# A change to a kernel

A Trainium2 kernel in raw Bass. Each change is traced through the code before it is run; then its result is given, and at the end why.

## The inputs

From the reference program:

~~~python
D_MODEL = 2048
BATCH = 1
SEQ = 256
DEPTH = 1
GRID_W = 64
CTX_LEN = 256
D_MIX = D_MODEL
HEAD_DIM = 128
D_ATTN = D_MIX // 2
N_Q_HEADS = D_ATTN // HEAD_DIM
N_KV_HEADS = 2
Q_PER_KV = N_Q_HEADS // N_KV_HEADS
D_KV = N_KV_HEADS * HEAD_DIM
WINDOW = 128
BLOCK = 128
D_GMLP = D_MIX // 4
N_GMLP_HEADS = D_GMLP // HEAD_DIM
GMLP_CHUNK = 128
D_CONV = D_MIX - D_ATTN - D_GMLP
CONV_WIDTH = 31
Q_END = D_ATTN
K_END = Q_END + D_KV
V_END = K_END + D_KV
G_END = V_END + 2 * D_GMLP
D_IN = G_END + 2 * D_CONV
N_EXPERTS = 16
N_EXPERT_GROUPS = 4
EXPERTS_PER_GROUP = N_EXPERTS // N_EXPERT_GROUPS
TOP_K = 2
D_EXPERT = 1024
ROPE_THETA = 10000.0
EPS = 1e-6
NEG_INF = -1e30
kernel_name = 'hybrid_parallel_heads_dit_block'
_drawn_inputs = setup_inputs
def setup_inputs(seed: int = 0) -> dict:
    key = jax.random.key(seed)
    ks = jax.random.split(key, 26)
    f32 = jnp.float32
    D = D_MODEL
    def nrm(k, shape, s):
        return jax.random.normal(k, shape, f32) * s
    return {
        'x': nrm(ks[0], (BATCH, SEQ, D), 1.0),
        'c': nrm(ks[1], (BATCH, D), 1.0),
        'ctx': nrm(ks[2], (BATCH, CTX_LEN, D), 1.0),
        'c_ctx': nrm(ks[3], (D,), 1.0),
        'w_mod': nrm(ks[4], (DEPTH, D, 6 * D), 0.5 * D ** -0.5),
        'b_mod': nrm(ks[5], (DEPTH, 6 * D), 0.02),
        'norm_mix_g': 1.0 + nrm(ks[6], (DEPTH, D), 0.02),
        'norm_ffn_g': 1.0 + nrm(ks[7], (DEPTH, D), 0.02),
        'w_in': nrm(ks[8], (DEPTH, D, D_IN), D ** -0.5),
        'w_out': nrm(ks[9], (DEPTH, D_MIX, D), D_MIX ** -0.5),
        'q_norm_g': 1.0 + nrm(ks[10], (DEPTH, HEAD_DIM), 0.02),
        'k_norm_g': 1.0 + nrm(ks[11], (DEPTH, HEAD_DIM), 0.02),
        'attn_sink': nrm(ks[12], (DEPTH, N_Q_HEADS), 0.5),
        'gmlp_ln_g': 1.0 + nrm(ks[13], (DEPTH, D_GMLP), 0.02),
        'gmlp_ln_b': nrm(ks[14], (DEPTH, D_GMLP), 0.02),
        'gmlp_w_s': nrm(ks[15], (DEPTH, N_GMLP_HEADS, GMLP_CHUNK, GMLP_CHUNK), GMLP_CHUNK ** -0.5),
        'gmlp_b_s': 1.0 + nrm(ks[16], (DEPTH, N_GMLP_HEADS, GMLP_CHUNK), 0.02),
        'conv_w': nrm(ks[17], (DEPTH, CONV_WIDTH, D_CONV), CONV_WIDTH ** -0.5),
        'conv_b': nrm(ks[18], (DEPTH, D_CONV), 0.02),
        'conv_ln_g': 1.0 + nrm(ks[19], (DEPTH, D_CONV), 0.02),
        'conv_ln_b': nrm(ks[20], (DEPTH, D_CONV), 0.02),
        'w_router': nrm(ks[21], (D, N_EXPERTS), D ** -0.5),
        'router_bias': nrm(ks[22], (N_EXPERTS,), 0.01),
        'w_gate': nrm(ks[23], (DEPTH, N_EXPERTS, D, D_EXPERT), D ** -0.5),
        'w_up': nrm(ks[24], (DEPTH, N_EXPERTS, D, D_EXPERT), D ** -0.5),
        'w_down': nrm(ks[25], (DEPTH, N_EXPERTS, D_EXPERT, D), D_EXPERT ** -0.5),
    }
def setup_inputs(seed=0):
    import zlib
    import numpy as np
    out = dict(_drawn_inputs(seed))
    spreads = {}
    factors = {'norm_mix_g': 5.218,
     'q_norm_g': 24.207,
     'k_norm_g': 25.789,
     'attn_sink': 8.0,
     'gmlp_ln_g': 33.024,
     'gmlp_ln_b': 34.322,
     'gmlp_b_s': 32.171,
     'conv_b': 64.0,
     'conv_ln_g': 200.0,
     'conv_ln_b': 64.0,
     'norm_ffn_g': 8.0,
     'router_bias': 7.804}
    for name, (base, spread) in spreads.items():
        noise = np.random.default_rng([zlib.crc32(name.encode()), seed]).standard_normal(out[name].shape)
        drawn = base * np.exp(spread * noise) if base else spread * noise
        out[name] = __import__('jax').numpy.asarray(drawn.astype(out[name].dtype))
    for name, factor in factors.items():
        out[name] = (out[name] * factor).astype(out[name].dtype)
    return out
~~~

## The kernel

This version passes the check below. Parts that the changes do not touch are left out, as marked.

~~~python
from contextlib import ExitStack
import numpy as np
import concourse.bass as bass
from concourse import mybir
F32 = mybir.dt.float32
I32 = mybir.dt.int32
ALU = mybir.AluOpType
ACT = mybir.ActivationFunctionType
AX = mybir.AxisListType
P = 128
D = 2048
KT = D // P
SEQ = 256
TT = SEQ // P
# ... lines 15 to 24 left out
SLOTS = 8
PRE_SLOTS = 6
HALF = D // 2
HALF_SLOTS = 4
CH = 2048
BASE, REST = 32, 64
BLK = BASE + REST
NBLK = -(-SEQ // BLK)
CAND = NBLK * NE
JOBS = NE + (2 * SEQ - NE) // BLK + 1
NUMBERS = 3 * JOBS
JCH = 24
OUT_PIECES = [(0, 0, 1024), (0, 1024, 2048), (1, 0, 1024), (1, 1024, 1536), (1, 1536, 2048)]
JPAIR = JCH // 2
FIRST_EXPERT = NE - 1
# ... lines 40 to 53 stand in the diff
    halves = {2: 0, 5: 1}
    hpos = 0
    for g in range(KV_, 7):
        for c in range(4):
            busy = (g, c) >= (Q1_, 3) and hpos < NH
            seq += [("win", g, 4 * c + i) for i in range(3)]
            if busy:
                seq.append(("head", hpos, 1))
            seq.append(("win", g, 4 * c + 3))
            if g == KV_:
                seq += [("gate", 3 * c + i) for i in range(3)]
            elif g == Q1_ and c < 2:
                seq += [("gate", 12 + 2 * c + i) for i in range(2)]
            seq += after.get((g, c), [])
            if busy:
                seq.append(("head", hpos, 2))
                hpos += 1
            if (g, c) >= (Q1_, 2) and hpos < NH:
# ... lines 72 to 85 stand in the diff
            ("route", 1)]
    for k in range(KT):
        seq.append(("first", k))
        if k in (7, 11):
            seq.append(("route", 2 if k == 7 else 3))
        if k == 9:
            seq.append(("kind",))
    return seq
SCHEDULE = make_schedule()
CHUNK_STEPS = [s for s in SCHEDULE if s[0] in ("mod", "wout", "gate") or (s[0] == "win" and s[2] % 4 == 0)]
NPRE = len(CHUNK_STEPS)
NUMBER = {s: n for n, s in enumerate(CHUNK_STEPS)}
def constants():
# ... lines 99 to 112 left out
    t = {
        "ident": p == c,
# ... lines 115 to 148 left out
CONST_AT, ALL_COLS, _ = constants()
CONST_COLS = CONST_AT["cos"][0]
def build(nc, x, ctx, params, consts, b_half, b_gate, w_mix, w_half, w_gmod, w_in, w_out, w_gate, w_up, w_down, out):
    with ExitStack() as stack:
        def sb(name, shape, dt=F32):
            return stack.enter_context(nc.sbuf_tensor(name, shape, dt))
        def sem(name):
            return stack.enter_context(nc.semaphore(name))
        ring = sb("ring", [P, SLOTS, CH])
        const = sb("const", [P, CONST_COLS])
        late = sb("late", [P, CH + PARAMS])
        rope_heads, param = late[:, 0:CH], late[:, CH:]
        big = sb("big", [P, 2 * TT * D + KT * 2 * SEQ + P])
        tokens = big[:, 0:2 * TT * D].rearrange("p (t d) -> p t d", t=2 * TT)
        nT_all = big[:, 2 * TT * D:]
        early = sb("early", [P, 2, D])
# ... lines 165 to 169 left out
        modcol = sb("modcol", [P, 5, KT, 2])
# ... lines 171 to 175 left out
        ss = sb("ss", [P, 8])
# ... lines 177 to 186 left out
        rope = rope_heads[:, 0:1024].rearrange("p (i t d) -> p i t d", i=4, t=TT)
        heads = rope_heads[:, 1024:2048]
        def k_(name):
            at, n = CONST_AT[name]
            if at >= CONST_COLS:
                return heads[:, at - CONST_COLS:at - CONST_COLS + n]
            return const[:, at:at + n]
# ... lines 194 to 196 left out
        ident, ones = k_("ident"), k_("ones")
# ... lines 198 to 203 left out
        mixT = tokens[:, TT:2 * TT, :].rearrange("p a d -> p (a d)").rearrange("p (k t) -> p k t", k=KT)
        nT = nT_all[:, 0:KT * 2 * SEQ].rearrange("p (k t) -> p k t", k=KT)
        hrT = nT_all[:, TT * D:2 * TT * D].rearrange("p (k t) -> p k t", k=KT)
# ... lines 207 to 211 left out
        xg_second = part(big, TT * D, KT * BLK).rearrange("p (k s) -> p k s", k=KT)
# ... lines 213 to 230 left out
        MORE = 2 * TT * D + TT * D + P
        job_pairs = [ring[:, i:i + 2, :].rearrange("p s n -> p (s n)") for i in (6, 0, 2, 4)]
        job_pairs += [big[:, MORE:MORE + 2 * CH], late[:, 0:2 * CH]]
        job_pairs += [nT_all[:, 0:2 * CH], big[:, TT * D:2 * TT * D], once[:]]
        total = nT_all[:, 0:TT * D].rearrange("p (t d) -> p t d", t=TT)
# ... lines 236 to 239 left out
        vbuf = bufA[:].rearrange("p (t n) -> p t n", t=TT)
        ubuf = bufB[:].rearrange("p (t n) -> p t n", t=TT)
        mix_g, ffn_g = par("gains")[:, 0:16], par("gains")[:, 16:32]
        b_s, cv_g, cv_b = par("b_s"), par("cv_g"), par("cv_b")
        b_mix = par("b_mix").rearrange("p (s k) -> p s k", s=2)
        half_slots = ring[:, PRE_SLOTS:SLOTS, :].rearrange("p s (h n) -> p (s h) n", h=2)
        ps = stack.enter_context(nc.psum_tensor("ps", [P, 8, N], F32))
        Z = [ps[:, i, :] for i in range(4)]
        S = [ps[:, 4, :], ps[:, 5, :]]
        C = [ps[:, 2, :], ps[:, 3, :]]
        T, M = ps[:, 6, :], ps[:, 7, :]
        Gb, Ub, Db = [ps[:, 1, 0:256], ps[:, 0, :]], [ps[:, 3, 0:256], ps[:, 2, :]], [ps[:, 0, :], ps[:, 2:4, :]]
# ... lines 252 to 259 stand in the diff
        shift_done = sem("shift_done")
        gate_bias_in, gate_saved = sem("gate_bias_in"), sem("gate_saved")
        first_ready, first_saved = sem("first_ready"), sem("first_saved")
        half_scaled = sem("half_scaled")
        half_free = sem("half_free")
        landed = [sem(f"landed{i}") for i in range(SLOTS)]
        job_landed = [sem(f"job_landed{i}") for i in range(len(job_pairs))]
        slot_free = sem("slot_free")
        zeroed = sem("zeroed")
        silu_done = sem("silu_done")
        sumsq_done, scaled, tokT_done = sem("sumsq_done"), sem("scaled"), sem("tokT_done")
        tokT_act, tokT_dve = sem("tokT_act"), sem("tokT_dve")
        row_done, row_saved, ext_done, modcol_saved = (sem(s) for s in (
            "row_done", "row_saved", "ext_done", "modcol_saved"))
        scale_done, nT_ready, nC_ready = sem("scale_done"), sem("nT_ready"), sem("nC_ready")
        a_saved, g_saved, conv_done = (sem(s) for s in ("a_saved", "g_saved", "conv_done"))
        csum_done, centred, csq_saved, csq_done, cnorm = (sem(s) for s in (
            "csum_done", "centred", "csq_saved", "csq_done", "cnorm"))
        conv_saved, csq_read = sem("conv_saved"), sem("csq_read")
        sq_saved, qk_read, v_saved, rope_done, headT_done, headT_saved = (sem(s) for s in (
            "sq_saved", "qk_read", "v_saved", "rope_done", "headT_done", "headT_saved"))
        score_done, neg_max, exp_done, den_done, probs_done, pT_done, pT0_saved, pT1_saved, pv_done, pv_saved = (
            sem(s) for s in ("score_done", "neg_max", "exp_done", "den_done", "probs_done", "pT_done",
                             "pT0_saved", "pT1_saved", "pv_done", "pv_saved"))
        gelu_v, v_ready, spatial_done, mixed_saved, gelu_u, gated, gatedT_done, gatedT_saved = (
            sem(s) for s in ("gelu_v", "v_ready", "spatial_done", "mixed_saved", "gelu_u", "gated",
                             "gatedT_done", "gatedT_saved"))
        bcast_done, bcast_saved = sem("bcast_done"), sem("bcast_saved")
        h_ready, hT_done, hT_saved, hsq_done, wr_ready = (sem(s) for s in (
            "h_ready", "hT_done", "hT_saved", "hsq_done", "wr_ready"))
        logit_done, logit_saved, score_saved, rbias_row, mask_ready, pos_done, cand_ready, candT_done = (
            sem(s) for s in ("logit_done", "logit_saved", "score_saved", "rbias_row", "mask_ready",
                             "pos_done", "cand_ready", "candT_done"))
        count_saved, order_done, table_oh, table_done, table_ready = (sem(s) for s in (
            "count_saved", "order_done", "table_oh", "table_done", "table_ready"))
        oh_ready, gathered, next_gathered, xg_ready, silu_saved, hidden_ready, total_ready = (sem(s) for s in (
            "oh_ready", "gathered", "next_gathered", "xg_ready", "silu_saved", "hidden_ready", "total_ready"))
        ehT_done, ehT_saved, scattered, summed = (sem(s) for s in (
            "ehT_done", "ehT_saved", "scattered", "summed"))
        outs_saved = [sem("outs0_saved"), sem("outs1_saved")]
        out_ready, out_sent = sem("out_ready"), sem("out_sent")
        dve_step, spread_saved = sem("dve_step"), sem("spread_saved")
        first_kind = sem("first_kind")
        block = stack.enter_context(nc.Block())
        def place(n):
            return (n - NPRE) % PRE_SLOTS
        def slot(n):
            return ring[:, place(n), :]
        def used_chunk(n):
            return PRE_SLOTS + n + 1
        def used(g):
            return used_chunk(NUMBER["win", g, 12])
# ... lines 312 to 316 left out
            each = next_pairs.count(s)
            return j * each + (first_pairs.count(s) - each + next_pairs[:p + 1].count(s))
        def last_use(p):
            s = next_pairs[p]
            if s in next_pairs[:p]:
                return 2 * max(q for q in range(p) if next_pairs[q] == s) + 1
            return 2 * max(q for q in range(JPAIR) if s in (first_pairs[q], next_pairs[q])) + 1 - JCH
        dve_count = [0]
        def link(ins):
            dve_count[0] += 1
            ins.then_inc(dve_step, 1)
            nc.vector.wait_ge(dve_step, dve_count[0])
# ... lines 329 to 335 stand in the diff
                    b, p, q = at
                    src = w_mix[(b * 2 + p) * 4 + q]
                elif kind == "win":
                    src = w_in[at[0] * 4 + at[1] // 4]
                elif kind == "wout":
                    src = w_out[at[0] * 4 + at[1]]
# ... lines 342 to 347 stand in the diff
                if s == 6:
                    sp.wait_ge(slot_free, used(U_))
                elif s == 8:
                    sp.wait_ge(half_free, 8)
                    sp.wait_ge(gatedT_done, 1)
                    sp.wait_ge(half_step, HALF_SLOTS + 6 * KT)
                elif s == 7:
                    sp.wait_ge(slot_free, used_out(3))
                elif s == 4:
                    sp.wait_ge(logit_done, 1)
                elif s == 5:
                    sp.wait_ge(cand_ready, 1)
                elif i < 9:
                    sp.wait_ge(slot_free, used_job(2 * s + 1 - SLOTS))
                else:
                    sp.wait_ge(slot_free, used_job(2 * first_pairs.index(s) + 1))
                sp.dma_start(job_pairs[s], weights[i // 4][FIRST_EXPERT, i % 4]).then_inc(job_landed[s], 16)
            sp.wait_ge(table_ready, 1)
            jobs = sp.value_load(n_i[0:1, NUMBERS:NUMBERS + 1], min_val=2, max_val=JOBS - 1)
            with sp.Fori(1, jobs) as j:
                e = sp.value_load(n_i[0:1, bass.ds(j, 1)], min_val=0, max_val=NE - 1)
                for i in range(JPAIR):
                    sp.wait_ge(slot_free, j * JCH + used_job(last_use(i)))
                    w = weights[i // 4][bass.ds(e, 1)].rearrange("e i p n -> (e i p) n")
                    s = next_pairs[i]
                    sp.dma_start(job_pairs[s], w[(i % 4) * P:(i % 4 + 1) * P, :]).then_inc(job_landed[s], 16)
            for q, (t, a, b) in enumerate(OUT_PIECES):
                sp.wait_ge(out_ready, q + 1)
                sp.dma_start(out[t * P:(t + 1) * P, a:b], total[:, t, a:b]).then_inc(out_sent, 16)
            sp.wait_ge(out_sent, 16 * len(OUT_PIECES))
        @block.gpsimd
        def _(pool):
            pool.memset(silu_c[:], 0.0).then_inc(zeroed, 1)
            pool.memset(yT[:], 0.0).then_inc(zeroed, 1)
# ... lines 382 to 387 stand in the diff
                pool.wait_ge(half_free, i + 1)
                pool.memset(halves[:, i % 2, :], 0.0).then_inc(half_zero, 1)
                pool.wait_ge(half_zero, i + 1)
                pool.dma_start(halves[0:1, i % 2, :], b_half[:, i * HALF:(i + 1) * HALF]).then_inc(bias_in, 16)
            def load_rows(m):
                if m % KT == 0:
                    start_half(m // KT)
                pool.wait_ge(half_step, m + 1)
                pool.dma_start(half_slots[:, m % HALF_SLOTS, :], w_half[m]).then_inc(half_in[m % HALF_SLOTS], 16)
            pool.memset(small[:, 60:61], 0.0).then_inc(half_free, 2)
            pool.memset(small[:, 59:60], 0.0).then_inc(half_step, HALF_SLOTS)
            for b in range(4):
                pool.wait_ge(scale_done, b + 1)
# ... lines 401 to 413 stand in the diff
            pe.wait_ge(const_in, 16)
            pe.wait_ge(silu_done, 1)
            for step in SCHEDULE:
                kind = step[0]
                n = NUMBER.get(step if kind != "win" else (kind, step[1], step[2] // 4 * 4))
                if n is not None:
                    pe.wait_ge(landed[place(n)], 16 * len(range(n, -1, -PRE_SLOTS)))
                if kind == "mod":
                    b, p, c4 = step[1:]
                    if c4 == 0:
                        if b:
                            pe.wait_ge(modcol_saved, 2 * b + p - 1)
                    for i in range(4):
                        mm = pe.matmul((T if p else M)[32 * i:32 * i + 32, :], silu_c[:, 4 * c4 + i, :],
                                       slot(n)[:, i * N:(i + 1) * N], start=(c4 == 0), stop=(c4 == 3))
                    mm.then_inc(slot_free, 1)
# ... lines 430 to 435 stand in the diff
                    mm.then_inc(ext_done, 1)
                elif kind == "tok":
                    t = step[1]
                    pe.wait_ge(scaled, t + 1)
                    for q in range(4):
                        if t >= 1:
                            pe.wait_ge(tokT_act if q % 2 else tokT_dve, 2 * (t - 1) + q // 2 + 1)
                        for i in range(4):
                            k = 4 * q + i
                            mm = pe.transpose(Z[q][:, i * P:(i + 1) * P], early[:, t % 2, k * P:(k + 1) * P], ident)
                        mm.then_inc(tokT_done, 1)
                elif kind == "half":
                    i = step[1]
                    pe.wait_ge(half_step, HALF_SLOTS + KT * (i + 1))
# ... lines 450 to 473 left out
                elif kind == "bcast":
# ... lines 475 to 481 left out
                elif kind == "win":
                    g, k = step[1:]
                    if k == 0:
# ... lines 485 to 487 left out
                        elif g == Q0_:
                            pe.wait_ge(rest_in, 16)
# ... lines 490 to 531 left out
                elif kind == "kT":
                    pe.wait_ge(rope_done, 2)
                    pe.wait_ge(v_saved, 2)
                    for t in range(2 * TT):
                        for h in range(NKV):
                            mm = pe.transpose(C[t // 2][:, h * SEQ + (t % 2) * P:h * SEQ + (t % 2 + 1) * P],
                                              heads[:, t * SEQ + h * HD:t * SEQ + (h + 1) * HD], ident)
                    mm.then_inc(headT_done, 1)
                elif kind == "qT":
                    pe.wait_ge(rope_done, 3 if step[1] else 1)
                    for t in range(TT):
                        for h in range(4):
                            mm = pe.transpose(S[t][:, h * P:(h + 1) * P],
                                              heads[:, t * N + h * HD:t * N + (h + 1) * HD], ident)
                    mm.then_inc(headT_done, 1)
                elif kind == "head":
                    h, part = step[1:]
                    kv = h // (NH // NKV)
                    if part == 0:
# ... lines 551 to 554 left out
                        for t in range(TT):
# ... lines 556 to 558 left out
                            mm = pe.matmul(C[t][:, (1 - t) * P:(2 - t) * P], ident, k_(f"mask{t}"),
                                           start=False, stop=True, skip_group_check=True)
                        mm.then_inc(score_done, 1)
                    elif part == 1:
# ... lines 563 to 567 left out
                        for t in range(TT):
                            for q in range(4):
                                mm = pe.transpose((C[0] if t else T)[:, q * P:(q + 1) * P],
                                                  probs[:, t, q * P:(q + 1) * P], ident)
# ... lines 572 to 579 left out
                elif kind == "spatial":
# ... lines 581 to 588 left out
                elif kind == "gated":
                    pe.wait_ge(gated, 1)
                    for t in range(TT):
                        for h in range(4):
                            mm = pe.transpose((C[0] if t else T)[:, h * P:(h + 1) * P],
                                              ubuf[:, t, h * HD:(h + 1) * HD], ident)
# ... lines 595 to 617 left out
                elif kind == "hT":
# ... lines 619 to 624 left out
                    for t in range(TT):
                        for i in range(4):
                            k = 4 * g + i
                            mm = pe.transpose((T if t else C[0])[:, i * P:(i + 1) * P], tokens[:, t, k * P:(k + 1) * P], ident)
# ... lines 629 to 650 left out
                elif kind == "route":
# ... lines 652 to 672 left out
                    elif part == 3:
                        pe.wait_ge(cand_ready, 1)
                        for t in range(TT):
                            for i in range(2):
                                mm = pe.transpose(C[0][0:CAND, (2 * t + i) * P:(2 * t + i + 1) * P],
                                                  cand[:, t, i, :], ident)
# ... lines 679 to 684 left out
                elif kind == "first":
# ... lines 686 to 692 left out
                    for t in range(TT):
                        mm = pe.matmul(bank[:, 0:BLK], tokens[:, t, k * P:(k + 1) * P], oh_rows[:, t, :],
                                       start=(t == 0), stop=(t == TT - 1))
                    mm.then_inc(gathered, 1)
                elif kind == "busy":
                    for _ in range(step[1]):
                        pe.matmul(Z[0], ident, k_("spread"), start=True, stop=True)
# ... lines 700 to 741 left out
            def gather(j, i, one_hot, adds):
# ... lines 743 to 745 left out
                for k in range(4 * i, 4 * i + 4):
                    at = k % 4 * BLK
                    for t in range(TT):
                        mm = pe.matmul(Yb[:, i, at:at + BLK], tokens[:, t, k * P:(k + 1) * P], one_hot[:, t, :],
                                       start=(t == 0), stop=(t == TT - 1))
                mm.then_inc(next_gathered, 1)
            def experts(j, parts, first=False, place=None, ahead=(0, 1)):
# ... lines 753 to 791 left out
                for i in parts:
                    for q in range(2 * (i + 1)):
                        pe.transpose(Gb[i][:, q * P:(q + 1) * P], hidden[i][:, q * P:(q + 1) * P], ident)
                for i in range(2):
                    for t in range(TT):
                        mm = pe.transpose(spreads[:, i, t * P:(t + 1) * P], oh_out[i][:, t, :], ident)
# ... lines 798 to 851 left out
                scatter(jobs, 0, parts=(0,))
                scatter(jobs, 1, ps[:, 0:4, :], parts=(0,))
            with pe.Else():
                scatter(jobs, 0)
                scatter(jobs, 1, ps[:, 0:4, :])
        @block.scalar
        def _(act):
            copy = nc.scalar.copy
            for t in range(2 * TT):
                act.dma_start(tokens[:, t, :], (x if t < TT else ctx)[(t % TT) * P:(t % TT + 1) * P, :]) \
                    .then_inc(tok_in if t < TT else ctx_in, 16)
            act.wait_ge(zeroed, 1)
# ... lines 864 to 875 stand in the diff
                    copy(nT[:, 4 * q:4 * q + 4, t * P:(t + 1) * P], Z[q].rearrange("p (k t) -> p k t", k=4)) \
                        .then_inc(tokT_act, 1)
# ... lines 878 to 885 stand in the diff
            save_rows(0, 1)
            for b in range(1, 4):
                for p in range(2):
                    act.wait_ge(ext_done, 2 * b - 1 + p)
                    save_rows(b, p)
            act.wait_ge(slot_free, used(A_))
            copy(bufA[:], ps[:, 0:2, :]).then_inc(a_saved, 1)
            act.wait_ge(slot_free, used(G_))
            act.activation(bufB[:], ps[:, 2:4, :], ACT.Sigmoid).then_inc(g_saved, 1)
            def squares(idx, bank):
                if idx:
                    act.wait_ge(rope_done, idx)
                act.activation(work[:].rearrange("p (t n) -> p t n", t=TT), ps[:, bank:bank + 2, :], ACT.Square) \
# ... lines 899 to 909 left out
            def save_qT(g):
                act.wait_ge(headT_done, 3 if g else 1)
                for t in range(TT):
                    last = copy(qT[:, 4 * g:4 * g + 4, t * P:(t + 1) * P], S[t].rearrange("p (h t) -> p h t", h=4))
                last.then_inc(headT_saved, 1)
            save_qT(0)
# ... lines 916 to 918 left out
            act.activation(w4, ps[:, 0:4, 0:SEQ], ACT.Square).then_inc(sq_saved, 1)
# ... lines 920 to 922 left out
            act.activation(bufA[:], bufB[:], ACT.Square).then_inc(csq_saved, 1)
# ... lines 924 to 932 left out
            def exps(h):
# ... lines 934 to 936 left out
                for t in range(TT):
                    act.activation(probs[:, t, :], C[t], ACT.Exp, bias=small[:, 2 + t:3 + t], scale=HD ** -0.5,
                                   accum_out=small[:, 4 + t:5 + t]).then_inc(exp_done, 1)
# ... lines 940 to 944 left out
                    act.wait_ge(pv_done, h)
                for t in range(TT):
                    act.wait_ge(pT_done, 2 * h + t + 1)
                    copy(probsT[:, :, t * P:(t + 1) * P], (C[0] if t else T).rearrange("p (k t) -> p k t", k=4)) \
                        .then_inc(pT1_saved if t else pT0_saved, 1)
            def save_pv(h):
                act.wait_ge(pv_done, h + 1)
                copy(mixT[:, h, :], C[1][:, 0:SEQ]).then_inc(pv_saved, 1)
            for h in range(NH):
                exps(h)
                if h in (2, 4):
                    conv_silu(h - 2)
# ... lines 957 to 980 stand in the diff
                if g:
                    act.wait_ge(hsq_done, 2 * g)
                for t in range(TT):
                    act.activation(probs[:, t, :], tokens[:, t, g * N:(g + 1) * N], ACT.Square,
                                   accum_out=hsq[:, t, g:g + 1]).then_inc(hsq_done, 1)
                act.wait_ge(hT_done, g + 1)
                for t in range(TT):
                    last = copy(hrT[:, 4 * g:4 * g + 4, t * P:(t + 1) * P], (T if t else C[0]).rearrange("p (k t) -> p k t", k=4))
                last.then_inc(hT_saved, 1)
                if g < 3:
                    save_half(3 + g)
            act.wait_ge(logit_saved, 1)
# ... lines 993 to 1009 left out
            def job_evac(j, parts, first=False, place=None):
# ... lines 1011 to 1016 left out
                if first:
                    act.wait_ge(slot_free, used_job(2 * first_pairs.index(6) + 1))
                    for t in range(TT):
                        last = copy(total[:, t, :], tokens[:, t, :])
# ... lines 1021 to 1058 left out
        def _(dve):
# ... lines 1060 to 1068 left out
            def save_tokT(t):
                for q in (0, 2):
                    dve.wait_ge(tokT_done, 4 * t + q + 1)
                    nc.vector.tensor_copy(nT[:, 4 * q:4 * q + 4, t * P:(t + 1) * P],
                                          Z[q].rearrange("p (k t) -> p k t", k=4)).then_inc(tokT_dve, 1)
# ... lines 1074 to 1076 left out
                tt(modcol[:, p, at], (T if p else M)[:, 0:8].rearrange("p (k r) -> p k r", r=2),
                   b_mix[:, p, at].unsqueeze(2).broadcast_to([P, 4, 2]), ALU.add).then_inc(modcol_saved, 1)
            half_count = [0]
            dve.wait_ge(silu_done, 1)
            def sum_rows(n):
                for m in range(half_count[0], half_count[0] + n):
                    if m % KT == 0:
                        dve.wait_ge(bias_in, 16 * (m // KT + 1))
                    dve.wait_ge(half_in[m % HALF_SLOTS], 16 * (m // HALF_SLOTS + 1))
                    dve.wait_ge(half_step, HALF_SLOTS + m)
                    total = halves[:, m // KT % 2, :]
                    stt(total, half_slots[:, m % HALF_SLOTS, :], silu_c[:, m % KT, 0:1], total, ALU.mult, ALU.add) \
                        .then_inc(half_step, 1)
# ... lines 1090 to 1095 stand in the diff
                    rsqrt(rs_tok[:, t:t + 2], stat[:, 0:2], stat[:, 4:6])
# ... lines 1097 to 1103 stand in the diff
            save_modcol(0, 1)
            for b in range(4):
                at = slice(4 * b, 4 * b + 4)
                dve.wait_ge(modcol_saved, 2 * b + 2)
                stt(scale_mix[:, at], modcol[:, 1, at], 1.0, mix_g[:, at].unsqueeze(2).broadcast_to([P, 4, 2]),
                    ALU.add, ALU.mult).then_inc(scale_done, 1)
                dve.wait_ge(scale_done, b + 1)
                if b == 0:
                    dve.wait_ge(tokT_act, 8)
                    dve.wait_ge(tokT_dve, 8)
# ... lines 1114 to 1120 stand in the diff
                    for i in range(2):
                        for t in range(TT):
                            g = qk_gain[:, i, :]
                            cs, sn = (k_(n)[:, t * HD:(t + 1) * HD] for n in ("cos", "sin"))
# ... lines 1125 to 1132 stand in the diff
            def head_norm(idx):
                dve.wait_ge(sq_saved, idx + 1)
                link(nc.vector.tensor_reduce(ss[:], work[:].rearrange("p (h d) -> p h d", h=8), AX.X, ALU.add))
                link(ts(ss[:], ss[:], 1.0 / HD, EPS, ALU.mult, ALU.add))
                rsqrt(stat[:], ss[:], small[:, 8:16])
            def rotate(z, at, n_heads, table, t):
                shape = [P, n_heads, 64]
                zh = z.rearrange("p (h d) -> p h d", d=HD)
                o = heads[:, at:at + n_heads * HD].rearrange("p (h d) -> p h d", d=HD)
                w = work[:, at:at + n_heads * HD].rearrange("p (h d) -> p h d", d=HD)
                last = tt(o, zh, rope[:, table, t:t + 1, :].broadcast_to([P, n_heads, HD]), ALU.mult)
                for a, b in ((0, 64), (64, 0)):
                    last = tt(w[:, :, a:a + 64], zh[:, :, b:b + 64],
                              rope[:, table + 1, t:t + 1, a:a + 64].broadcast_to(shape), ALU.mult)
# ... lines 1147 to 1161 left out
            sum_rows(4)
# ... lines 1163 to 1180 left out
            ts(small[:, 32:33], small[:, 63:64], 1.0, None, ALU.mult).then_inc(conv_done, 1)
            head_norm(1)
            dve.wait_ge(headT_done, 1)
            dve.wait_ge(v_saved, 2)
            for t in range(TT):
                link(rotate(ps[:, t, 0:SEQ], t * SEQ, NKV, 2, t))
            for t in range(TT):
                last = tt(heads[:, N + t * SEQ:N + (t + 1) * SEQ].rearrange("p (h d) -> p h d", d=HD),
                          C[t][:, 0:SEQ].rearrange("p (h d) -> p h d", d=HD),
                          qk_gain[:, 1:2, :].broadcast_to([P, NKV, HD]), ALU.mult)
            last.then_inc(qk_read, 1)
            dve.wait_ge(qk_read, 2)
            finish_heads(N)
# ... lines 1194 to 1200 stand in the diff
            def head_max(h):
                dve.wait_ge(score_done, h + 1)
                link(nc.vector.tensor_reduce(small[:, 0:2], ps[:, 2:4, :], AX.X, ALU.max))
                ts(small[:, 2:4], small[:, 0:2], -(HD ** -0.5), neg_sink[:, h:h + 1], ALU.mult, ALU.min) \
                    .then_inc(neg_max, 1)
            def head_probs(h):
                dve.wait_ge(exp_done, 4 * h + 4)
                link(tt(small[:, 4:6], small[:, 4:6], small[:, 6:8], ALU.add))
                link(nc.vector.reciprocal(small[:, 4:6], small[:, 4:6]))
# ... lines 1210 to 1224 stand in the diff
                sum_rows(1)
                head_probs(h)
                if h == 1:
                    head_norm(2)
                elif h == 2:
                    rotate_q(2, 4)
                elif h == 6:
                    dve.wait_ge(gelu_v, 1)
                    for t in range(TT):
                        link(nc.vector.bn_stats(small[:, 16 + 6 * t:22 + 6 * t], vbuf[:, t, :]))
# ... lines 1235 to 1246 stand in the diff
                last = tt(vbuf[:, t, :].rearrange("p (h d) -> p h d", h=4),
                          (C[0] if t else T).rearrange("p (h d) -> p h d", h=4),
                          b_s.unsqueeze(2).broadcast_to([P, 4, HD]), ALU.add)
            last.then_inc(mixed_saved, 1)
            dve.wait_ge(mixed_saved, 1)
# ... lines 1252 to 1258 stand in the diff
                    dve.wait_ge(half_saved, 6)
                    link(stt(scale_ffn[:], modcol[:, 4, :, 0], 1.0, ffn_g, ALU.add, ALU.mult))
                    tt(wr_scaled[:], wr, scale_ffn[:].unsqueeze(2).broadcast_to([P, KT, NE]), ALU.mult) \
                        .then_inc(wr_ready, 1)
                    dve.wait_ge(shift_done, 1)
                    nc.vector.tensor_copy(rrow, Z[0][0:1, 0:NE]).then_inc(rbias_row, 1)
                dve.wait_ge(slot_free, used_out(g))
                b = 4 if g % 2 else 0
                for t in range(TT):
                    last = tt(work[:, t * N:(t + 1) * N], ps[:, b + t, :], gate_b[:, g * N:(g + 1) * N], ALU.mult)
                link(last)
                h_g = tokens[:, 0:TT, g * N:(g + 1) * N]
# ... lines 1271 to 1275 left out
            link(ts(stat[:, 0:2], stat[:, 0:2], 1.0 / D, EPS, ALU.mult, ALU.add))
# ... lines 1277 to 1473 left out
def kernel(**inputs):
# ... lines 1475 to 1477 left out
    w_mod, w_in = a["w_mod"].reshape(D, 6 * D), a["w_in"].reshape(D, 3584)
    b_mod = a["b_mod"].reshape(6 * D)
    def tiles(w, cols):
# ... lines 1481 to 1487 left out
    small = {
# ... lines 1489 to 1491 left out
        "b_mix": columns(b_mod[0:2 * D], 2 * KT),
# ... lines 1493 to 1502 left out
    packed = {
        "x": a["x"].reshape(SEQ, D), "ctx": a["ctx"].reshape(SEQ, D),
        "params": np.concatenate([small[k] for k, _ in PARAM_COLS], 1),
        "tables": np.concatenate([np.broadcast_to(v, (P, v.shape[1])) for v in tables.values()], 1),
        "b_half": b_mod[2 * D:6 * D].reshape(1, 4 * D),
        "b_gate": np.repeat(b_mod[5 * D:6 * D].reshape(4, N), P // 4, 0),
        "w_mix": tiles(w_mod, [p * D + b * N for b in range(4) for p in range(2)]),
        "w_half": w_mod[:, 2 * D:5 * D].reshape(KT, P, 6, HALF).transpose(2, 0, 1, 3).reshape(6 * KT, P, HALF),
        "w_gmod": w_mod[:, 5 * D:6 * D].reshape(KT, P, D),
        "w_in": tiles(w_in, [at for _, at in GROUPS]),
        "w_out": tiles(a["w_out"].reshape(D, D), [g * N for g in range(4)]),
        "w_gate": expert_tiles(a["w_gate"]), "w_up": expert_tiles(a["w_up"]),
        "w_down": a["w_down"].reshape(NE, 4, 2, P, D).transpose(0, 1, 3, 2, 4).reshape(NE, 4, P, 2 * D),
# ... lines 1516 to 1522 left out
    out = nc.dram_tensor("out_dram", (SEQ, D), F32, kind="ExternalOutput").ap()
    build(nc, *args, out)
    r = run_bass_kernel_spmd(nc, [arrays], core_ids=[0])
    return r.results[0]["out_dram"].reshape(1, SEQ, D)
~~~

## The check

Each version is built for the chip and then run in the instruction-level simulator with its race detector on. The run must end, and the outputs must be finite and agree with the reference within bounds. A version can fail by a data race, a semaphore race, a deadlock, NaN or inf, wrong values, a read of memory that it has not written, or a refusal by the build. The simulator fills memory that was never written with NaN and refuses most reads of bytes that still belong to an earlier tile.

## Change 1, to the kernel above

~~~diff
--- before.py
+++ after.py
@@ -40,14 +40,15 @@
 GROUPS = [("a", 2560), ("g", 3072), ("q0", 0), ("kv", 1024), ("q1", 512), ("v", 2048), ("u", 1536)]
 A_, G_, Q0_, KV_, Q1_, V_, U_ = range(7)
 def make_schedule():
-    seq = [("tok", 0), ("tok", 1)] + [("mod", 0, 0, c) for c in range(4)]
-    seq += [("tok", 2), ("tok", 3), ("ext", 0, 0)] + [("mod", 0, 1, c) for c in range(4)] + [("ext", 0, 1)]
+    seq = [("mod", 0, 0, c) for c in range(3)] + [("tok", 0), ("tok", 1), ("mod", 0, 0, 3)]
+    seq += [("mod", 0, 1, c) for c in range(2)] + [("tok", 2), ("tok", 3), ("ext", 0, 0)]
+    seq += [("mod", 0, 1, c) for c in range(2, 4)] + [("ext", 0, 1)]
     for b in range(4):
         mods = [("mod", b + 1, p, c) for p in range(2) for c in range(4)] if b < 3 else []
         win = [[("win", g, 4 * b + i) for i in range(4)] for g in (A_, G_, Q0_)]
-        seq += mods[0:3] + win[0]
-        seq += mods[3:6] + win[1][0:2] + [("ext", b + 1, 0)] * (b < 3) + win[1][2:4]
-        seq += mods[6:8] + win[2][0:2] + [("ext", b + 1, 1)] * (b < 3) + win[2][2:4]
+        seq += win[0] + mods[0:4]
+        seq += win[1][0:2] + [("ext", b + 1, 0)] * (b < 3) + win[1][2:4]
+        seq += mods[4:8] + win[2][0:1] + [("ext", b + 1, 1)] * (b < 3) + win[2][1:4]
     after = {
         (KV_, 1): [("qT", 0)], (Q1_, 0): [("convsum",)], (Q1_, 1): [("kT",)], (Q1_, 2): [("convsq",)], (V_, 2): [("qT", 1)],
     }
@@ -72,14 +73,14 @@
                 seq.append(("head", hpos, 0))
                 if hpos in halves:
                     seq.append(("half", halves[hpos]))
-    seq += [("spatial",), ("bcast", 0), ("bcast", 1)]
-    after = {(0, 0): [("bcast", 2), ("bcast", 3)], (0, 1): [("gated",)], (0, 3): [("half", 2)], (1, 3): [("half", 3)],
+    seq += [("spatial",), ("bcast", 0)]
+    after = {(0, 0): [("bcast", 1), ("gated",), ("bcast", 2)], (0, 1): [("bcast", 3)], (0, 3): [("half", 2)], (1, 3): [("half", 3)],
              (2, 2): [("half", 4)], (3, 1): [("half", 5)], (3, 2): [("shift",), ("logits", 0), ("logits", 1), ("logits", 2)],
              (3, 3): [("shift_rows",)]}
     for g in range(4):
         for c in range(4):
             seq.append(("wout", g, c))
-            if g and c == 0:
+            if g and c == 1:
                 seq.append(("hT", g - 1))
             seq += after.get((g, c), [])
     seq += [("busy", 2), ("hT", 3), ("busy", 1), ("logits", 3), ("gate_b", 0), ("gate_b", 1), ("busy", 4),
@@ -252,8 +253,8 @@
         spreads = ps[:, 3, :].rearrange("p (i n) -> p i n", i=2)
         Yb = ps[:, 4:8, :]
         pair = {A_: 0, G_: 2, Q0_: 4, KV_: 0, Q1_: 4, V_: 0, U_: 4}
-        par_in, const_in, tok_in, ctx_in, rest_in, misc_in = (sem(s) for s in (
-            "par_in", "const_in", "tok_in", "ctx_in", "rest_in", "misc_in"))
+        par_in, const_in, table_in, tok_in, ctx_in, rest_in, misc_in = (sem(s) for s in (
+            "par_in", "const_in", "table_in", "tok_in", "ctx_in", "rest_in", "misc_in"))
         half_in = [sem(f"half_in{i}") for i in range(HALF_SLOTS)]
         bias_in, half_zero = sem("bias_in"), sem("half_zero")
         half_step, half_done, half_saved = sem("half_step"), sem("half_done"), sem("half_saved")
@@ -329,7 +330,7 @@
         @block.sync
         def _(sp):
             sp.dma_start(param[:, 0:FIRST_PARAMS], params[:, 0:FIRST_PARAMS]).then_inc(par_in, 16)
-            sp.dma_start(const[:], consts[:, 0:CONST_COLS]).then_inc(const_in, 16)
+            sp.dma_start(ident, consts[:, 0:P]).then_inc(const_in, 16)
             for n, (kind, *at) in enumerate(CHUNK_STEPS):
                 sp.wait_ge(slot_free, n + 1)
                 if kind == "mod":
@@ -342,6 +343,8 @@
                 else:
                     src = w_gmod[at[0]]
                 sp.dma_start(slot(n), src).then_inc(landed[place(n)], 16)
+                if n == PRE_SLOTS - 1:
+                    sp.dma_start(const[:, P:], consts[:, P:CONST_COLS]).then_inc(table_in, 16)
             weights = (w_gate, w_up, w_down)
             for i in (5, 2, 0, 1, 3, 4, 6, 7, 8, 9, 10, 11):
                 s = first_pairs[i]
@@ -382,6 +385,7 @@
             pool.memset(small[:, 63:64], 0.0).then_inc(slot_free, PRE_SLOTS)
             pool.memset(small[:, 61:62], 0.0).then_inc(summed, 4)
             pool.memset(small[:, 62:63], 0.0).then_inc(scattered, 4)
+            pool.wait_ge(ctx_in, 16 * TT)
             pool.dma_start(heads[:, 0:ALL_COLS - CONST_COLS], consts[:, CONST_COLS:ALL_COLS]).then_inc(misc_in, 16)
             pool.dma_start(param[:, FIRST_PARAMS:PARAMS], params[:, FIRST_PARAMS:PARAMS]).then_inc(rest_in, 16)
             def start_half(i):
@@ -401,13 +405,9 @@
                 for k in range(4 * b, 4 * b + 4):
                     pool.tensor_scalar(nT[:, k, SEQ:2 * SEQ], nT[:, k, SEQ:2 * SEQ], scale_mix[:, k, 1:2],
                                        modcol[:, 0, k, 1:2], ALU.mult, ALU.add).then_inc(nC_ready, 1)
-                for m in range(HALF_SLOTS) if b == 0 else range(HALF_SLOTS + 3 * (b - 1), HALF_SLOTS + 3 * b):
-                    load_rows(m)
             pool.wait_ge(ext_done, 8)
             pool.dma_start(modrow[:, 1, :], b_gate[:, :]).then_inc(gate_bias_in, 16)
-            for m in range(HALF_SLOTS + 9, 5 * KT):
-                load_rows(m)
-            for m in range(5 * KT, 6 * KT):
+            for m in range(6 * KT):
                 load_rows(m)
         @block.tensor
         def _(pe):
@@ -430,6 +430,8 @@
                 elif kind == "ext":
                     b, p = step[1:]
                     pe.wait_ge(row_saved, 2 * b + p + 1)
+                    if b == 0 and p == 0:
+                        pe.wait_ge(table_in, 16)
                     for q in range(4):
                         mm = pe.matmul((T if p else M)[:, 2 * q:2 * q + 2], modrow[:, p, q * P:(q + 1) * P],
                                        k_("sel"), start=True, stop=True)
@@ -864,12 +866,13 @@
             act.wait_ge(par_in, 16)
             act.activation(silu_c[:, :, 0:2], par("c").rearrange("p (k r) -> p k r", r=2), ACT.Silu) \
                 .then_inc(silu_done, 1)
-            for t in range(2 * TT):
-                if t % TT == 0:
-                    act.wait_ge(ctx_in if t else tok_in, 16 * TT)
-                nowhere = ring[:, PRE_SLOTS + t % TT, :] if t >= TT else nT_all[:, t * D:(t + 1) * D]
-                act.activation(nowhere, tokens[:, t, :], ACT.Square,
-                               accum_out=ss[:, t:t + 1]).then_inc(sumsq_done, 1)
+            def squares_of(tiles):
+                for t in tiles:
+                    if t % TT == 0:
+                        act.wait_ge(ctx_in if t else tok_in, 16 * TT)
+                    nowhere = ring[:, PRE_SLOTS + t % TT, :] if t >= TT else nT_all[:, t * D:(t + 1) * D]
+                    act.activation(nowhere, tokens[:, t, :], ACT.Square,
+                                   accum_out=ss[:, t:t + 1]).then_inc(sumsq_done, 1)
             def save_tokT(t):
                 for q in (1, 3):
                     act.wait_ge(tokT_done, 4 * t + q + 1)
@@ -878,8 +881,10 @@
             def save_rows(b, p):
                 act.wait_ge(slot_free, used_chunk(NUMBER["mod", b, p, 3]))
                 copy(modrow[:, p, :], T if p else M).then_inc(row_saved, 1)
+            squares_of(range(TT))
             save_tokT(0)
             save_tokT(1)
+            squares_of(range(TT, 2 * TT))
             save_rows(0, 0)
             save_tokT(2)
             save_tokT(3)
@@ -957,24 +962,27 @@
                 if h == 1:
                     act.wait_ge(slot_free, used(Q1_))
                     squares(2, 4)
-                if h == 3:
-                    save_qT(1)
                 if h == 5:
                     act.wait_ge(slot_free, used(V_))
                     act.activation(bufA[:], ps[:, 0:2, :], ACT.Gelu_apprx_tanh).then_inc(gelu_v, 1)
                 if h in (2, 5):
                     save_half(h // 3)
                 save_pT(h)
+                if h == 3:
+                    save_qT(1)
                 save_pv(h)
             act.wait_ge(slot_free, used(U_))
             act.activation(bufB[:], ps[:, 4:6, :], ACT.Gelu_apprx_tanh).then_inc(gelu_u, 1)
-            for i in range(4):
+            def save_gate(i):
                 act.wait_ge(bcast_done, i + 1)
                 copy(gate_b[:, i * N:(i + 1) * N], M).then_inc(bcast_saved, 1)
+            for i in range(3):
+                save_gate(i)
             act.wait_ge(gatedT_done, 1)
             for t in range(TT):
                 last = copy(mixT[:, 8:12, t * P:(t + 1) * P], (C[0] if t else T).rearrange("p (h t) -> p h t", h=4))
             last.then_inc(gatedT_saved, 1)
+            save_gate(3)
             save_half(2)
             for g in range(4):
                 act.wait_ge(h_ready, g + 1)
@@ -1090,6 +1098,8 @@
                 half_count[0] += n
             dve.wait_ge(par_in, 16)
             for t in range(2 * TT):
+                if t == TT:
+                    save_tokT(t - 1)
                 if t % TT == 0:
                     dve.wait_ge(sumsq_done, t + TT)
                     link(ts(stat[:, 0:2], ss[:, t:t + 2], 1.0 / D, EPS, ALU.mult, ALU.add))
@@ -1097,7 +1107,7 @@
                 if t >= 2:
                     dve.wait_ge(tokT_done, 4 * (t - 1))
                 ts(early[:, t % 2, :], tokens[:, t, :], rs_tok[:, t:t + 1], None, ALU.mult).then_inc(scaled, 1)
-                if t:
+                if t % TT:
                     save_tokT(t - 1)
             save_tokT(3)
             save_modcol(0, 0)
@@ -1114,7 +1124,7 @@
                 for k in range(4 * b, 4 * b + 4):
                     ts(nT[:, k, 0:SEQ], nT[:, k, 0:SEQ], scale_mix[:, k, 0:1], modcol[:, 0, k, 0:1],
                        ALU.mult, ALU.add).then_inc(nT_ready, 1)
-                if b == 0:
+                if b == 1:
                     dve.wait_ge(misc_in, 16)
                     dve.wait_ge(rest_in, 16)
                     link(ts(neg_sink[:], sink, -1.0, None, ALU.mult))
@@ -1125,8 +1135,6 @@
                             link(tt(rope[:, 2 * i, t, :], cs, g, ALU.mult))
                             for a, b in ((0, 64), (64, 0)):
                                 link(tt(rope[:, 2 * i + 1, t, a:a + 64], sn[:, a:a + 64], g[:, b:b + 64], ALU.mult))
-                if b:
-                    sum_rows(3)
                 if b < 3:
                     save_modcol(b + 1, 0)
                     save_modcol(b + 1, 1)
@@ -1194,7 +1202,7 @@
             dve.wait_ge(csum_done, 1)
             link(ts(bc[:, 0, :], T[:, 0:SEQ], 1.0 / N, None, ALU.mult))
             tt(acc, acc, bc[:, 0:1, :].broadcast_to([P, 4, SEQ]), ALU.subtract).then_inc(centred, 1)
-            sum_rows(3)
+            sum_rows(5)
             dve.wait_ge(gate_bias_in, 16)
             dve.wait_ge(slot_free, used_chunk(NUMBER["gate", KT - 1]))
             tt(modrow[:, 1, :], M, modrow[:, 1, :], ALU.add).then_inc(gate_saved, 1)
@@ -1210,15 +1218,16 @@
                 for t in range(TT):
                     last = ts(probs[:, t, :], probs[:, t, :], small[:, 4 + t:5 + t], None, ALU.mult)
                 last.then_inc(probs_done, 1)
+            sum_rows(7)
             dve.wait_ge(centred, 1)
             dve.wait_ge(csq_done, 1)
             ts(bc[:, 0, :], T[:, SEQ:N], 1.0 / N, EPS, ALU.mult, ALU.add).then_inc(csq_read, 1)
             head_max(0)
+            head_probs(0)
             dve.wait_ge(csq_read, 1)
             rsqrt(bc[:, 1, :], bc[:, 0, :], bc[:, 2, :])
-            head_probs(0)
             tt(acc, acc, bc[:, 1:2, :].broadcast_to([P, 4, SEQ]), ALU.mult).then_inc(cnorm, 1)
-            sum_rows(5)
+            sum_rows(1)
             dve.wait_ge(probs_done, 1)
             for h in range(1, NH):
                 head_max(h)
@@ -1235,12 +1244,13 @@
                         link(nc.vector.bn_aggr(small[:, 28 + 2 * t:30 + 2 * t], small[:, 16 + 6 * t:22 + 6 * t]))
                         link(ts(stat[:, t:t + 1], small[:, 29 + 2 * t:30 + 2 * t], EPS, None, ALU.add))
                     rsqrt(stat[:, 2:4], stat[:, 0:2], stat[:, 4:6])
+                elif h == 7:
                     for t in range(TT):
                         link(ts(vbuf[:, t, :], vbuf[:, t, :], small[:, 28 + 2 * t:29 + 2 * t], stat[:, 2 + t:3 + t],
                                 ALU.subtract, ALU.mult))
                     link(tt(vbuf, vbuf, gm_gb[:, 0:1, :].broadcast_to([P, TT, N]), ALU.mult))
                     tt(vbuf, vbuf, gm_gb[:, 1:2, :].broadcast_to([P, TT, N]), ALU.add).then_inc(v_ready, 1)
-                sum_rows((4, 4, 0, 4, 4, 4, 0, 4)[h])
+                sum_rows((1, 2, 1, 5, 5, 5, 0, 4)[h])
                 dve.wait_ge(probs_done, h + 1)
             dve.wait_ge(spatial_done, 1)
             for t in range(TT):
@@ -1252,7 +1262,7 @@
             dve.wait_ge(gelu_u, 1)
             tt(bufB[:], bufB[:], bufA[:], ALU.mult).then_inc(gated, 1)
             for g in range(4):
-                sum_rows((15, 16, 10, 7)[g])
+                sum_rows((15, 15, 13, 7)[g])
                 if g == 0:
                     dve.wait_ge(bcast_saved, 4)
                 if g == 3:
~~~

### Trace

1. Hunks in order.
   - Schedule: the `mod`/`tok` prologue, the per-b `mods`/`win` mix, `bcast` and `gated` placement, and `hT` moved from c==0 to c==1.
   - New `table_in`.
   - SP: `ident` and `const[:, P:]` load separately.
   - Pool: waits `ctx_in`; all `load_rows` move after `ext_done` 8.
   - PE: waits `table_in` at `ext` (0,0).
   - ACT: squares are split in two, `save_qT(1)` is later, gate saves are reordered.
   - DVE: `save_tokT` order changes; the rope setup moves from trip b==0 to b==1; `sum_rows` counts are redistributed; the `cnorm` order and the h==7 v-norm change.

2. Prologue. ACT does `squares_of(range(TT))`, giving `sumsq_done` 2. DVE at t=0 waits `t + TT` = 2, then scales twice. PE runs `mod` 0..2, then `tok` 0 and 1, which wait `scaled` 1 and 2. DVE runs `save_tokT(0)` inside t=1, and `save_tokT(1)` at t==TT before waiting `sumsq_done` 4. ACT runs `save_tokT(1)` before squares 2 and 3, and that needs only `tokT_done` 8. `tok` 2 waits `scaled` 3, and `early[:, 0]` is rewritten after `tokT_done` 4. Each wait has an earlier source, so there is no cycle.

3. Constants. Can `table_in` be late for ever? SP issues it after n=5, and chunks 0..5 need `slot_free` 6 at most. The pool's memset supplies that with `then_inc(slot_free, PRE_SLOTS)`. The first printed PE use outside `ident` is `k_("sel")`, behind the new wait. The layout lines of `constants()` are mostly left out, but `ident` is the first key printed, which fits columns 0:P. DVE's `cos` and `sin` lie in `heads` and wait `misc_in`.

4. Pool. `pool.wait_ge(ctx_in, 16 * TT)` needs 32, from two DMAs of 16 that ACT issues before any wait. The full count is awaited, which the Trainium skill page on DMA requires before the data counts as landed. `zeroed` and `slot_free` are incremented earlier in pool order, so nothing closes a loop.

5. Row counts, DVE against 6*KT = 96. Printed calls: 4 + 5 + 7 + 1 = 17. The loop h=1..7 adds 7 single rows plus 2+1+5+5+5+0+4 = 22, giving 46. Then 15+15+13+7 = 50 brings the total to 96.
   - Half 0 needs 16 rows, and 16 are summed before `head_max(0)`.
   - Half 1 needs 32, and 34 are summed after h=4.
   - Half 2 needs 48, and g=0 reaches 61, below row 64, which would need half 2 freed.
   - g=1 reaches 76, below 80. g=2 reaches 89, with half 3 earlier on PE. g=3 ends at 96.

   The counts balance.

6. Tail of the schedule. PE order is `bcast` 0, `wout` (0,0), `bcast` 1, `gated`, `bcast` 2, `wout` (0,1), `bcast` 3. ACT saves gates 0..2, then waits `gatedT_done`, then saves gate 3. `gated` needs DVE's `gated` semaphore, which needs `gelu_u`, set before the gate saves. `bcast` 3 needs at most the save of gate 2, which precedes the `gatedT_done` wait. The exact `bcast` waits are left out. No cycle shows.

7. DVE b loop, with the rope block now under `if b == 1:`. The block contains `for a, b in ((0, 64), (64, 0)):` in the same Python scope as `for b in range(4):`. What is b afterwards? The last pair is (64, 0), so b is 0. Under the former `if b == 0:` this restored the value b already had. Now trip 1 leaves the block with b = 0.

8. The next lines are `if b < 3: save_modcol(b + 1, 0)` and `save_modcol(b + 1, 1)`. By trip:
   - Trip 0 calls save_modcol(1,0) and (1,1), and `modcol_saved` reaches 4.
   - Trip 1 should call block 2, but with b = 0 it calls (1,0) and (1,1) again, writing `modcol[:, p, 4:8]` a second time; the count reaches 6.
   - Trip 2 is rebound by `range` to 2 and calls block 3; the count reaches 8.

   Block 2, `modcol[:, 0:2, 8:12]`, is never saved.

9. Is the repeated read of `M[:, 0:8]` ordered with PE? PE's `mod` (2,0,0) writes M after `pe.wait_ge(modcol_saved, 2 * b + p - 1)` = 3, already met in trip 0. The exact wait inside `save_modcol` is left out, but for arguments (1,0) it passed in trip 0 and so cannot stand for PE's later block-2 matmuls. The repeated read's own increment is the fifth, and PE does not await it before `mod` (2,0,*). So neither write-before-read nor read-before-write is ordered. Similarly `mod` (2,1,0) waits only 4 and writes T.

10. Do the two meet in time? In trip 1 `nT_ready` is raised before the rope block. PE runs `win` A of block 1 and then `mods[0:4]` of block 2 into M, while DVE performs two by two groups of three linked operations. DVE then reads M. The PSUM page of the Trainium skill makes TensorE writing and VectorE reading one bank at once a hardware collision. Even with no overlap in time, the accesses have no ordering edge.

11. A second unordered pair is on `modcol`. Pool, released by `scale_done` 2, reads `modcol[:, 0, k, 1:2]` for k = 4..7. DVE rewrites those columns in trip 1 with no wait on `nC_ready` in the printed lines.

12. Later effect. Trip 2 waits `modcol_saved` 2*2+2 = 6, met by the duplicates. It then computes `scale_mix[:, 8:12]` from `modcol[:, 1, 8:12]`, which nothing has written. That gives NaN or an unwritten read, after the races in trip 1. Does it deadlock first? `mod` (3,0,0) needs 5 and `mod` (3,1,0) needs 6; both are reached, and trip 3 needs 8, also reached. The semaphores flow on and hide the missing block.

13. Remaining places. `save_qT(1)` after `save_pT(3)` still precedes `save_pv(3)`; the qT consumer wait is left out. The v-norm at h==7 reads `stat[:, 2:4]` from h==6, and between them only `head_max`, `sum_rows` and `head_probs` run, in `small`, `probs` and `halves`. `cnorm` after `head_probs(0)` keeps its `csq_read` wait.

14. Weighing. The rebinding of b in trip 1 is certain at build time. Its first consequence is an unordered DVE read of banks M and T against PE's block-2 modulation matmuls, plus an overwrite of `modcol` against Pool's reads. The unwritten block 2 is consumed one trip later and would show as NaN or an uninitialised read if the race were not reported first. The forecast is a data race.

Verdict before the run: it fails with a data race (chance of passing: 3 in 100).

### Result

The version read memory that it had not written, or went out of bounds.

~~~text
RuntimeError: Attempt to read data for sbuf tensor modcol (id: 14) accessed memory that's uninitialized
~~~

## Trying a fix

Steps 7, 8 and 12 found this: the rope block's `for a, b` rebinds `b` to 0 in trip 1, so block 2 of `modcol` is never saved, and the message names `modcol` as uninitialized. The rope pair needs another name; then every later use of `b` is right.

~~~diff
--- before.py
+++ after.py
@@ -1134,6 +1134,6 @@
                             cs, sn = (k_(n)[:, t * HD:(t + 1) * HD] for n in ("cos", "sin"))
                             link(tt(rope[:, 2 * i, t, :], cs, g, ALU.mult))
-                            for a, b in ((0, 64), (64, 0)):
-                                link(tt(rope[:, 2 * i + 1, t, a:a + 64], sn[:, a:a + 64], g[:, b:b + 64], ALU.mult))
+                            for a, o in ((0, 64), (64, 0)):
+                                link(tt(rope[:, 2 * i + 1, t, a:a + 64], sn[:, a:a + 64], g[:, o:o + 64], ALU.mult))
                 if b < 3:
                     save_modcol(b + 1, 0)
~~~

With `b` left at 1, trip 1 calls `save_modcol(2, 0)` and `save_modcol(2, 1)`, so `modcol[:, 0:2, 8:12]` is written before trip 2 reads it, and block 1 is not rewritten. No count changes, and the rope values stay the same. The remaining risk is a second fault in the moved schedule steps or row counts, whose waits are partly left out; the printed counts reach 96 and show no cycle, so a pass is likely. Chance of passing: 88 in 100.

The patched version passed the check.

The pass confirms that the rebinding of `b` was the fault and that no second one fails this check; the patched version was not run on a chip. The patch cures the fault: the rope slices stay the same and block 2 is saved in trip 1. It adds no wait and gives up no part of the change. The similar pair loop in `rotate` has its own function scope and needs no mending.

## Why change 1 failed

The deciding rule is Python's scoping, seen in the code: a `for` loop opens no scope, so an inner target overwrites the outer index until `range` binds it again. Before the change the block ran in the trip whose index equalled the leftover 0. A chip would be harmed (not run): by the code, block 2's scale and shift never reach their columns, so stale bytes would modulate both token sets there.

The trace in hindsight. Steps 7, 8 and 12 found the cause and the failing read; step 14 ranked it wrong. It put "an unordered DVE read of banks M and T" first because it precedes the read in program order. The missing ordering edges in steps 9 and 11 follow from the printed lines, as far as these go (the wait inside `save_modcol` is left out), but no time overlap was shown. Step 10 asked "Do the two meet in time?" and never settled it: PE's `mod` chunks of block 2 come after four `win` steps and their own loads, while the moved block is 13 linked operations (the `neg_sink` one and 12 for `rope`). The run does not show whether the detector would have reported either pair.

The unwritten read needs no overlap at all. DVE meets its wait by its own increments and reads columns nothing writes, on every schedule. Ranking the certain unwritten read first would have pointed there.

Both races named come from the duplicate saves, so the patched version has neither. The row counts of step 5 recount correctly to 96.

To carry over. When a block moves to another trip of an unrolled Python loop, check whether an inner loop rebinds the outer index and which later lines of that trip use it. In a forecast, an unwritten read that happens on every schedule shows if no race is reported first, and the missing ordering edge is a fault to mend whether or not an overlap has been shown.
